# A change to a kernel

A Trainium2 kernel in Tile. Each change is traced through the code before it is run; then its result is given, and at the end why.

## The inputs

From the reference program:

~~~python
D_MODEL = 4096
BATCH = 1
SEQ = 256
DEPTH = 1
D_MIX = D_MODEL
HEAD_DIM = 128
W_A = 3 * D_MIX // 8
W_B = 5 * D_MIX // 16
W_C = D_MIX - W_A - W_B
H_A = W_A // HEAD_DIM
H_B = W_B // HEAD_DIM
CONV_WIDTH = 31
CHUNK = 128
POOL_WINDOWS = (2, 4, 8, 16)
N_POOL_GROUPS = len(POOL_WINDOWS)
C_GROUP = W_C // N_POOL_GROUPS
EPS = 1e-6
COL_WIDTHS = (W_A, W_A, W_A, W_B, W_B, W_B, W_C, W_C)
P_IN = 3 * W_A + 3 * W_B + 2 * W_C
SPLITS = (W_A, 2 * W_A, 3 * W_A, 3 * W_A + W_B, 3 * W_A + 2 * W_B, 3 * W_A + 3 * W_B, 3 * W_A + 3 * W_B + W_C)
kernel_name = "hybrid_conv_gmlp_pool_parallel_heads"
_first_inputs = setup_inputs
_narrow_inputs = setup_inputs
_drawn_inputs = setup_inputs
def setup_inputs(seed: int = 0) -> dict:
    key = jax.random.key(seed)
    ks = jax.random.split(key, 20)
    f32 = jnp.float32
    nrm = lambda k, shape, scale: jax.random.normal(k, shape, f32) * scale
    return {
        "x": nrm(ks[0], (BATCH, SEQ, D_MODEL), 1.0),
        "norm_g": 1.0 + nrm(ks[1], (DEPTH, D_MODEL), 0.02),
        "w_in": nrm(ks[2], (DEPTH, D_MODEL, P_IN), D_MODEL ** -0.5),
        "conv_w": nrm(ks[3], (DEPTH, CONV_WIDTH, W_A), CONV_WIDTH ** -0.5),
        "conv_b": nrm(ks[4], (DEPTH, W_A), 0.02),
        "a_ln_g": 1.0 + nrm(ks[5], (DEPTH, W_A), 0.02),
        "a_ln_b": nrm(ks[6], (DEPTH, W_A), 0.02),
        "a_pw": nrm(ks[7], (DEPTH, W_A, W_A), W_A ** -0.5),
        "b_ln_g": 1.0 + nrm(ks[8], (DEPTH, W_B), 0.02),
        "b_ln_b": nrm(ks[9], (DEPTH, W_B), 0.02),
        "b_ws": nrm(ks[10], (DEPTH, H_B, CHUNK, CHUNK), CHUNK ** -0.5),
        "b_bias": 1.0 + nrm(ks[11], (DEPTH, H_B, CHUNK), 0.02),
        "c_w": nrm(ks[12], (DEPTH, N_POOL_GROUPS, C_GROUP, C_GROUP), C_GROUP ** -0.5),
        "c_scale": 1.0 + nrm(ks[13], (DEPTH, W_C), 0.1),
        "w_out": nrm(ks[14], (DEPTH, D_MIX, D_MODEL), D_MIX ** -0.5),
        "final_g": 1.0 + nrm(ks[15], (D_MODEL,), 0.02),
    }
def setup_inputs(seed=0):
    import zlib
    import numpy as np
    out = dict(_first_inputs(seed))
    spreads = {}
    factors = {'norm_g': 4.441,
     'conv_b': 33.108,
     'a_ln_g': 64.0,
     'a_ln_b': 64.0,
     'b_ln_g': 44.379,
     'b_ln_b': 40.729,
     'b_bias': 31.315,
     'final_g': 7.997,
     'c_scale': 4.339}
    for name, (base, spread) in spreads.items():
        noise = np.random.default_rng([zlib.crc32(name.encode()), seed]).standard_normal(out[name].shape)
        drawn = base * np.exp(spread * noise) if base else spread * noise
        out[name] = __import__('jax').numpy.asarray(drawn.astype(out[name].dtype))
    for name, factor in factors.items():
        out[name] = (out[name] * factor).astype(out[name].dtype)
    return out
def setup_inputs(seed=0):
    out = dict(_narrow_inputs(seed))
    wider = {'a_ln_g': 8.74,
     'a_ln_b': 9.02,
     'b_ln_g': 5.36,
     'b_ln_b': 5.35,
     'b_bias': 5.15,
     'c_scale': 5.21,
     'final_g': 3.18}
    for name, times in wider.items():
        mean = out[name].mean()
        out[name] = (mean + times * (out[name] - mean)).astype(out[name].dtype)
    return out
def setup_inputs(seed=0):
    import zlib
    import numpy as np
    out = dict(_drawn_inputs(seed))
    spreads = {}
    factors = {}
    for name, (base, spread) in spreads.items():
        noise = np.random.default_rng([zlib.crc32(name.encode()), seed]).standard_normal(out[name].shape)
        drawn = base * np.exp(spread * noise) if base else spread * noise
        out[name] = __import__('jax').numpy.asarray(drawn.astype(out[name].dtype))
    for name, factor in factors.items():
        out[name] = (out[name] * factor).astype(out[name].dtype)
    return out
~~~

## The kernel

This version passes the check below.

~~~python
from collections import deque
from contextlib import ExitStack
import numpy as np
import concourse.bass as bass
import concourse.tile as tile
from concourse import mybir
from concourse._compat import with_exitstack
F32 = mybir.dt.float32
F32R = mybir.dt.float32r
AF = mybir.ActivationFunctionType
ALU = mybir.AluOpType
PSUM = bass.MemoryType.PSUM
P = 128
D = 4096
S = 256
W_A, W_B, W_C = 1536, 1280, 1280
TA, TB, TC = W_A // P, W_B // P, W_C // P
KT = D // P
TAPS = 31
PAD = TAPS - 1
CPAD = 16
POOL_WINDOWS = (2, 4, 8, 16)
EPS = 1e-6
GELU_C = 0.044715
GELU_S = 1.5957691216057308
SUB = 1024
HELD = 5
TOKENS_AT = 28
WARM = 10
ISSUE_ORDER = mybir.DependencyInfo(mybir.DependencyClass.NoSync, mybir.DependencyReason.DATA)
OFF = np.cumsum([0, W_A, W_A, W_A, W_B, W_B, W_B, W_C, W_C])
FIRST = [(n, int(OFF[i]) + m * P, 4, m) for m in range(0, TA, 4) for n, i in (("a_val", 0), ("a_glu", 1))]
V_COL = int(OFF[4])
V_CHUNKS = [(0, 512), (512, 512), (1024, 256)]
REST = [
    ("b_u", int(OFF[3]), TB, 0),
    ("b_gate", int(OFF[5]), TB, 0),
    ("c_in", int(OFF[6]), TC, 0),
    ("c_gate", int(OFF[7]), TC, 0),
    ("a_gate", int(OFF[2]), TA, 0),
]
def tiles_of(sections):
    return [(name, first + i, col + i * P) for name, col, n, first in sections for i in range(n)]
def groups_of(sections):
    t = tiles_of(sections)
    return [t[i : i + 4] for i in range(0, len(t), 4)]
C_BLOCKS = {0: [0, 1, 2], 1: [0, 1, 2], 2: [0, 1, 2, 3, 4], 3: [2, 3, 4], 4: [2, 3, 4]}
C_PIECES = [[0, 1], [2], [3, 4]]
FIRST_X = [2, 4, 4, 4, 6, 6, 6]
FIRST_W = [[512, 512, 1024], [1024, 1024], [1024, 1024]]
C_GROUP = W_C // len(POOL_WINDOWS)
PAIRED = [5, 6, 7, 8, 9, 10, 11, 13]
ORDER = [0, 5, 1, 6, 2, 7, 8, 3, 9, 4, 10, 11, 12, 13, 14, 15]
LAST_ORDER = [0, 5, 1, 6, 2, 7, 8, 3, 9, 10, 4, 11, 13, 12, 14, 15]
PN = 0
PCW = PN + KT
PCB = PCW + TA * TAPS
PLG = PCB + TA
PLB = PLG + TA
PCS = PLB + TA
NPAR = PCS + TC
@with_exitstack
def trunk(ctx: ExitStack, tc: tile.TileContext, x, xt, params, w1, wv, w2, w_pw, w_c, w_o, wst, bbias, blg, blb, fg, out):
    nc = tc.nc
    const = ctx.enter_context(tc.tile_pool(name="const", bufs=1))
    acts = ctx.enter_context(tc.tile_pool(name="acts", bufs=1))
    ctx.enter_context(tc.tile_pool(name="edge", bufs=1, side="right")).tile([P, 96], F32, name="edge")
    ring = ctx.enter_context(tc.tile_pool(name="ring", bufs=1, side="right"))
    front_ctx = ExitStack()
    weights = {"raw": front_ctx.enter_context(tc.tile_pool(name="raws", bufs=1, side="right")), "bufs": 4, "more": None, "at": 0}
    gate = front_ctx.enter_context(tc.tile_pool(name="gate", bufs=1, side="right"))
    ps = ctx.enter_context(tc.tile_pool(name="ps", bufs=1, space=PSUM))
    turns = {"acc": deque((1, 2, 3, 4, 6, 8)), "aux": deque((5, 7))}
    def bank(i):
        return ps.tile([P, 512], F32, tag=f"q{i}", name=f"q{i}", bufs=1)
    def in_turn(kind):
        turns[kind].rotate(-1)
        return bank(turns[kind][-1])
    def raw_tile(name):
        return weights["raw"].tile([P, 2048], F32, tag="raw", name=name, bufs=weights["bufs"])
    def f32(ap):
        return ap.bitcast(F32)
    CREDIT = 1100
    urgent, slow = deque(), deque()
    credit, clock, asleep, last_split, last_load = [0], [0], {}, [], []
    def traced():
        return nc.cur_bb.bb.instructions
    def step(q, task):
        at = len(traced())
        try:
            n = next(task)
            if n < 0:
                asleep[task] = clock[0] - n
            else:
                credit[0] -= n
        except StopIteration:
            q.remove(task)
        if q is slow and last_split:
            for ins in traced()[at:]:
                if ins.engine == mybir.EngineType.DVE:
                    tc.add_manual_dep(ins, last_split[0].name, ISSUE_ORDER, reason="no sooner than its share")
    def run_one():
        for q in (urgent, slow):
            for task in q:
                if asleep.get(task, 0) <= clock[0]:
                    step(q, task)
                    return True
                if q is urgent:
                    break
        return False
    def run_beside():
        clock[0] += 1
        credit[0] = min(credit[0] + CREDIT, 2 * CREDIT)
        while credit[0] > 0 and run_one():
            pass
    def finish(task):
        while task in slow:
            step(slow, task)
    def finish_all():
        while urgent or slow:
            clock[0] += 1
            run_one()
    def ew(n, mode=1):
        return int(65 + n / 0.96 / mode)
    def ew3(n):
        return int(130 + n / 0.96)
    E = ew(S)
    WAIT = -3
    AHEAD = 2
    pending = deque()
    def use_next():
        hi, lo, use = pending.popleft()
        use(hi, lo)
    def feed(hi, lo, use):
        pending.append((hi, lo, use))
        if len(pending) > AHEAD:
            use_next()
    def drain():
        while pending:
            use_next()
    class Source:
        def __init__(self, ap, order=None):
            self.ap, self.at = ap, 0
            self.order = deque(order or [])
        def load(self, n, parts=None):
            t = raw_tile("w_raw")
            at = 0
            if self.order:
                self.at = self.order.popleft() * P * 2048
            for w in parts or [n]:
                src = self.ap[self.at : self.at + P * w].rearrange("(p n) -> p n", p=P)
                nc.sync.dma_start(out=t[:, at : at + w], in_=src)
                if last_load:
                    tc.add_manual_dep(traced()[-1], last_load[0].name, ISSUE_ORDER, reason="in the order of use")
                last_load[:] = traced()[-1:]
                self.at += P * w
                at += w
            return t
    def split(raw, parts=1):
        n = raw.shape[-1]
        weights["at"] += 1
        if weights["more"] and weights["at"] % HELD < HELD - 3:
            pool, bufs = weights["more"], HELD - 3
        else:
            pool, bufs = ring, 3
        hi, lo = [pool.tile([P, SUB], F32R, tag=t, name=f"w_{t}", bufs=bufs) for t in ("hi", "lo")]
        for i in range(parts):
            w = slice(i * n // parts, (i + 1) * n // parts)
            nc.scalar.copy(out=hi[:, w], in_=raw[:, w])
            nc.vector.tensor_tensor(out=lo[:, w], in0=raw[:, w], in1=f32(hi[:, w]), op=ALU.subtract)
        last_split[:] = traced()[-1:]
        return hi, lo
    def stream(source, n_k, width, use):
        nk = SUB // width
        per = 2 * nk
        for k0 in range(0, n_k, per):
            raw = source.load(per * width)
            for j in range(0, per, nk):
                hi, lo = split(raw[:, j * width : (j + nk) * width])
                feed(
                    hi.rearrange("p (k w) -> p k w", k=nk),
                    lo.rearrange("p (k w) -> p k w", k=nk),
                    lambda h, l, k=k0 + j: use(k, nk, h, l),
                )
                run_beside()
    par = const.tile([P, NPAR], F32, name="par")
    nc.scalar.dma_start(out=par[:, :KT], in_=params[:, :KT])
    src_w1, src_wv, src_w2 = Source(w1), Source(wv), Source(w2)
    ones = const.tile([P, P], F32, name="ones")
    nc.gpsimd.memset(ones, 1.0)
    ident = const.tile([P, P], F32, name="ident")
    nc.gpsimd.memset(ident, 0.0)
    nc.gpsimd.affine_select(
        out=ident, in_=ident, compare_op=ALU.not_equal, fill=1.0, base=0, pattern=[[-1, P]], channel_multiplier=1
    )
    recip = const.tile([P, CPAD], F32, name="recip")
    for t in range(CPAD):
        nc.gpsimd.memset(recip[:, t : t + 1], 1.0 / (t + 1))
    r_tok = const.tile([P, 2], F32, name="r_tok")
    bias = const.tile([P, TB], F32, name="bias")
    tmp_ctx = ExitStack()
    tmp = tmp_ctx.enter_context(tc.tile_pool(name="tmp", bufs=1))
    def small(name, shape, bufs=2):
        return tmp.tile(shape, F32, tag=name, name=name, bufs=bufs)
    def rsqrt(out_ap, a, n, tag):
        s = small(f"{tag}_s", [P, n], 1)
        nc.scalar.activation(out=s, in_=a, func=AF.Sqrt)
        y = small(f"{tag}_y", [P, n], 1)
        nc.vector.reciprocal(out=y, in_=s)
        nc.vector.tensor_tensor(out=s, in0=y, in1=y, op=ALU.mult)
        nc.vector.tensor_tensor(out=s, in0=s, in1=a, op=ALU.mult)
        nc.vector.tensor_scalar(out=s, in0=s, scalar1=-0.5, scalar2=1.5, op0=ALU.mult, op1=ALU.add)
        nc.vector.tensor_tensor(out=out_ap, in0=y, in1=s, op=ALU.mult)
    warm_ps = in_turn("aux")
    for _ in range(WARM):
        nc.tensor.matmul(warm_ps[:, :P], lhsT=ones, rhs=ones, start=True, stop=True)
    warm = const.tile([P, 1], F32, name="warm")
    nc.scalar.activation(out=warm, in_=ones[:, :1], func=AF.Sigmoid)
    def act_tile():
        return acts.tile([P, 2, 2, P], F32R, tag="act", name="act", bufs=KT)
    def by_token(ap):
        return ap.rearrange("p (c t) -> p c t", c=2)
    def to_act(src, scale=None):
        t = act_tile()
        src = by_token(src)
        if scale is None:
            nc.scalar.copy(out=t[:, :, 0], in_=src)
            nc.vector.tensor_tensor(out=t[:, :, 1], in0=src, in1=f32(t[:, :, 0]), op=ALU.subtract)
        else:
            nc.scalar.activation(out=t[:, :, 0], in_=src, func=AF.Copy, scale=scale)
            nc.vector.scalar_tensor_tensor(
                out=t[:, :, 1], in0=src, scalar=scale, in1=f32(t[:, :, 0]), op0=ALU.mult, op1=ALU.subtract
            )
        return t
    xhl = []
    def load_xt(k0, n):
        raw = raw_tile("x_raw")
        src = xt[k0 * P * S : (k0 + n) * P * S].rearrange("(p n) -> p n", p=P)
        nc.sync.dma_start(out=raw[:, : n * S], in_=src)
        for j in range(n):
            k = k0 + j
            xhl.append(to_act(raw[:, j * S : (j + 1) * S], par[:, PN + k : PN + k + 1]))
    def turned(rows, m):
        ps = in_turn("aux")
        for c in range(2):
            nc.tensor.transpose(ps[:, c * P : (c + 1) * P], rows[:, c, m * P : (m + 1) * P], ident)
        return ps[:, :S]
    def token_factors():
        ssq = small("ssq_x", [P, 2, 2], 1)
        for c in range(2):
            for h in range(2):
                raw = raw_tile("x_rows")
                nc.sync.dma_start(out=raw, in_=x[c * P : (c + 1) * P, h * 2048 : (h + 1) * 2048])
                nc.scalar.activation(out=raw, in_=raw, func=AF.Square, accum_out=ssq[:, c, h : h + 1])
                yield -2
        a = small("a_x", [P, 2], 1)
        nc.vector.tensor_tensor(out=a, in0=ssq[:, :, 0], in1=ssq[:, :, 1], op=ALU.add)
        nc.vector.tensor_scalar(out=a, in0=a, scalar1=1.0 / D, scalar2=EPS, op0=ALU.mult, op1=ALU.add)
        yield -1
        rsqrt(r_tok, a, 2, "rv")
        yield -1
    def rows_product(ps, c, hi, lo, act, i, w0, w, f, l):
        hi, lo = [a[:, i, w0 : w0 + w] if len(a.shape) == 3 else a[:, i] for a in (hi, lo)]
        nc.tensor.matmul(ps[:, :w], lhsT=act[:, c, 0], rhs=hi, start=f, stop=False)
        nc.tensor.matmul(ps[:, :w], lhsT=act[:, c, 0], rhs=lo, start=False, stop=False)
        nc.tensor.matmul(ps[:, :w], lhsT=act[:, c, 1], rhs=hi, start=False, stop=l)
    def project_rows(source, rhs, w, evacuate, done=None):
        acc = []
        n_k = len(rhs)
        def use(k0, nk, hi, lo):
            for c in range(2):
                if k0 == 0:
                    acc.append(in_turn("acc"))
                for i in range(nk):
                    k = k0 + i
                    rows_product(acc[c], c, hi, lo, rhs[k], i, 0, w, k == 0, k == n_k - 1)
            if k0 + nk == n_k:
                evacuate(acc)
            if done:
                done(k0 + nk)
        stream(source, n_k, w, use)
    mid_ctx = ExitStack()
    mid = mid_ctx.enter_context(tc.tile_pool(name="mid", bufs=1))
    c_a = mid.tile([P, TA, S], F32, name="c_a")
    u_b = mid.tile([P, 2, W_B], F32, name="u_b")
    v = mid.tile([P, 2, W_B], F32, tag="m2", name="v")
    ws_sb = gate.tile([P, W_B], F32, tag="m3", name="ws_sb")
    h_a = gate.tile([P, TA, PAD + S], F32, tag="m1", name="h_a")
    late, tasks = {}, {}
    nc.gpsimd.memset(h_a[:, :, :PAD], 0.0)
    def r_of(c):
        return r_tok[:, c : c + 1]
    def normed(out_ap, pss, o, w):
        for c in range(2):
            nc.scalar.activation(out=out_ap[:, c], in_=pss[c][:, o : o + w], func=AF.Copy, scale=r_of(c))
    def sigmoid_of(z, **kw):
        s = small("s", [P, 512], 5)[:, : z.shape[-1]]
        nc.scalar.activation(out=s, in_=z, func=AF.Sigmoid, **kw)
        return s
    def to_channels(rows, out_of, n):
        for m in range(0, n, 2):
            ps = in_turn("aux")
            for i in range(2):
                for c in range(2):
                    at = (2 * i + c) * P
                    nc.tensor.transpose(ps[:, at : at + P], rows[:, c, (m + i) * P : (m + i + 1) * P], ident)
            yield 0
            nc.scalar.copy(out=out_of(m), in_=ps.rearrange("p (m t) -> p m t", m=2))
            yield 0
    def post_val(pss, col, o, w):
        late["hv"] = small("hv", [P, 2, 512], 1)
        normed(late["hv"], pss, o, w)
        yield 0
    def post_glu(pss, col, o, w):
        hv = late["hv"]
        for c in range(2):
            s = sigmoid_of(pss[c][:, o : o + w], scale=r_of(c))
            yield 0
            nc.vector.tensor_tensor(out=hv[:, c], in0=hv[:, c], in1=s, op=ALU.mult)
            yield ew(w)
        yield -1
        first = col // P
        yield from to_channels(hv, lambda m: h_a[:, first + m : first + m + 2, PAD:], w // P)
        slow.append(conv_a(first))
    def gelu(z, n):
        q = small("s", [P, 512], 5)[:, :n]
        nc.scalar.activation(out=q, in_=z, func=AF.Square)
        yield 0
        nc.vector.tensor_scalar(out=q, in0=q, scalar1=GELU_C, scalar2=1.0, op0=ALU.mult, op1=ALU.add)
        nc.vector.tensor_tensor(out=q, in0=q, in1=z, op=ALU.mult)
        yield ew(n, 2) + ew(n)
        nc.scalar.activation(out=q, in_=q, func=AF.Sigmoid, scale=GELU_S)
        yield 0
        nc.vector.tensor_tensor(out=z, in0=z, in1=q, op=ALU.mult)
        yield ew(n)
    def post_u(pss, col, o, w):
        normed(u_b[:, :, col : col + w], pss, o, w)
        yield 0
        for c in range(2):
            yield from gelu(u_b[:, c, col : col + w], w)
    def post_v(pss, col, o, w):
        normed(v[:, :, col : col + w], pss, o, w)
        yield 0
        for c in range(2):
            yield from gelu(v[:, c, col : col + w], w)
        if col + w == W_B:
            slow.appendleft(norm_v())
    def silu(out_ap, ps, c):
        s = sigmoid_of(ps, scale=r_of(c))
        yield 0
        nc.vector.scalar_tensor_tensor(
            out=s if out_ap is None else out_ap, in0=ps, scalar=r_of(c), in1=s, op0=ALU.mult, op1=ALU.mult
        )
        yield ew3(ps.shape[-1])
        return s
    def post_b_gate(pss, col, o, w):
        for c in range(2):
            s = yield from silu(None, pss[c][:, o : o + w], c)
            z = u_b[:, c, col : col + w]
            nc.vector.tensor_tensor(out=z, in0=z, in1=s, op=ALU.mult)
            yield ew(w)
    def post_c_in(pss, col, o, w):
        if "c" not in late:
            finish(tasks["mix"])
            late["c"] = mid.tile([P, TC, CPAD + S], F32, tag="m2", name="c_in")
            late["c_gate"] = gate.tile([P, 2, W_C], F32, tag="m3", name="c_gate")
            nc.gpsimd.memset(late["c"][:, :, :CPAD], 0.0)
        rows = small("hv", [P, 2, 512], 1)
        normed(rows[:, :, :w], pss, o, w)
        yield -1
        first = col // P
        yield from to_channels(rows, lambda m: late["c"][:, first + m : first + m + 2, CPAD:], w // P)
        if col + w == W_C:
            tasks["pool"] = pool_c()
            slow.append(tasks["pool"])
    def post_c_gate(pss, col, o, w):
        for c in range(2):
            yield from silu(late["c_gate"][:, c, col : col + w], pss[c][:, o : o + w], c)
    def post_a_gate(pss, col, o, w):
        if "a_gate" not in late:
            late["a_gate"] = gate.tile([P, 2, W_A], F32, tag="m1", name="a_gate")
        for c in range(2):
            yield from silu(late["a_gate"][:, c, col : col + w], pss[c][:, o : o + w], c)
    POST = {
        "a_val": post_val,
        "a_glu": post_glu,
        "b_u": post_u,
        "b_v": post_v,
        "b_gate": post_b_gate,
        "c_in": post_c_in,
        "c_gate": post_c_gate,
        "a_gate": post_a_gate,
    }
    def sections_of(group):
        out = []
        for name, m, _ in group:
            if out and out[-1][0] == name:
                out[-1][2] += P
            else:
                out.append([name, m * P, P])
        return out
    def evacuate_in(chunk):
        def evacuate(pss):
            while len(urgent) > 3:
                clock[0] += 1
                run_one()
            o = 0
            for name, col, w in chunk:
                urgent.append(POST[name](pss, col, o, w))
                o += w
        return evacuate
    def conv_a(first):
        for m0 in (first, first + 2):
            for j in range(TAPS):
                for m in (m0, m0 + 1):
                    w = par[:, PCW + m * TAPS + j : PCW + m * TAPS + j + 1]
                    src = h_a[:, m, j : j + S]
                    if j == 0:
                        nc.vector.tensor_scalar(
                            out=c_a[:, m], in0=src, scalar1=w, scalar2=par[:, PCB + m : PCB + m + 1], op0=ALU.mult, op1=ALU.add
                        )
                    else:
                        nc.vector.scalar_tensor_tensor(
                            out=c_a[:, m], in0=src, scalar=w, in1=c_a[:, m], op0=ALU.mult, op1=ALU.add
                        )
                yield 2 * ew3(S)
        if first + 4 == TA:
            tasks["norm_a"] = norm_a()
            slow.append(tasks["norm_a"])
    def over_channels(acc):
        ps = in_turn("aux")
        nc.tensor.matmul(ps[:, :S], lhsT=ones, rhs=acc, start=True, stop=True)
        return ps[:, :S]
    def norm_a():
        acc = small("ln_acc", [P, S], 1)
        nc.vector.tensor_tensor(out=acc, in0=c_a[:, 0], in1=c_a[:, 1], op=ALU.add)
        yield E
        for m in range(2, TA):
            nc.vector.tensor_tensor(out=acc, in0=acc, in1=c_a[:, m], op=ALU.add)
            yield E
        yield WAIT
        ps = over_channels(acc)
        yield WAIT
        mu = small("ln_mu", [P, S], 1)
        nc.scalar.activation(out=mu, in_=ps, func=AF.Copy, scale=1.0 / W_A)
        yield E
        acc2 = small("ln_acc", [P, S], 1)
        for m in range(TA):
            nc.vector.tensor_tensor(out=c_a[:, m], in0=c_a[:, m], in1=mu, op=ALU.subtract)
            yield E
            s = acc2 if m == 0 else small("s", [P, 512], 5)[:, :S]
            nc.scalar.activation(out=s, in_=c_a[:, m], func=AF.Square)
            yield E
            if m:
                nc.vector.tensor_tensor(out=acc2, in0=acc2, in1=s, op=ALU.add)
        yield WAIT
        ps = over_channels(acc2)
        yield WAIT
        a = small("ln_mu", [P, S], 1)
        nc.scalar.activation(out=a, in_=ps, func=AF.Copy, scale=1.0 / W_A, bias=EPS)
        yield E
        rs = small("ln_rs", [P, S], 1)
        rsqrt(rs, a, S, "ra")
        yield 6 * E
        for m in range(TA):
            g, b = par[:, PLG + m : PLG + m + 1], par[:, PLB + m : PLB + m + 1]
            z = c_a[:, m]
            nc.vector.tensor_tensor(out=z, in0=z, in1=rs, op=ALU.mult)
            nc.vector.tensor_scalar(out=z, in0=z, scalar1=g, scalar2=b, op0=ALU.mult, op1=ALU.add)
            s = sigmoid_of(z)
            yield E + ew(S, 2)
            nc.vector.tensor_tensor(out=z, in0=z, in1=s, op=ALU.mult)
            yield E
    def norm_v():
        stats = small("bn", [P, 2, len(V_CHUNKS), nc.vector.BN_STATS_DIM], 1)
        mv = small("bn_mv", [P, 2, 2], 1)
        for c in range(2):
            for i, (c0, w) in enumerate(V_CHUNKS):
                nc.vector.bn_stats(out=stats[:, c, i], in_=v[:, c, c0 : c0 + w])
                yield ew(w)
            nc.vector.bn_aggr(out=mv[:, c], in_=stats[:, c])
            yield E // 4
        a = small("bn_a", [P, 2], 1)
        nc.vector.tensor_scalar(out=a, in0=mv[:, :, 1], scalar1=EPS, scalar2=None, op0=ALU.add)
        rs = small("bn_rs", [P, 2], 1)
        rsqrt(rs, a, 2, "rv")
        yield WAIT
        for c0, w in V_CHUNKS:
            gb = {}
            for name, src in (("g", blg), ("b", blb)):
                t = small("gb", [P, 512], 2)
                nc.sync.dma_start(out=t[:, :w], in_=src[c0 : c0 + w].partition_broadcast(P))
                gb[name] = t[:, :w]
            yield 0
            for c in range(2):
                z = v[:, c, c0 : c0 + w]
                nc.vector.scalar_tensor_tensor(out=z, in0=z, scalar=mv[:, c, 0:1], in1=gb["g"], op0=ALU.subtract, op1=ALU.mult)
                yield ew3(w)
                nc.vector.scalar_tensor_tensor(out=z, in0=z, scalar=rs[:, c : c + 1], in1=gb["b"], op0=ALU.mult, op1=ALU.add)
                yield ew3(w)
    def mix_b():
        for h in range(TB):
            at = slice(h * P, (h + 1) * P)
            ps = in_turn("aux")
            nc.tensor.matmul(ps[:, :S], lhsT=ws_sb[:, at], rhs=v[:, :, at], start=True, stop=True)
            yield -2
            z = u_b[:, :, at]
            nc.vector.scalar_tensor_tensor(
                out=z, in0=by_token(ps[:, :S]), scalar=bias[:, h : h + 1], in1=z, op0=ALU.add, op1=ALU.mult
            )
            yield ew3(S)
    def pool_c():
        c = late["c"]
        for m in range(TC):
            halves = [(0, P, (m * P) // C_GROUP)]
            if (m * P) // C_GROUP != (m * P + P - 1) // C_GROUP:
                halves = [(0, 64, (m * P) // C_GROUP), (64, P, (m * P + 64) // C_GROUP)]
            src = c[:, m]
            sums = [src]
            for lvl in range(max(g for _, _, g in halves) + 1):
                step = 1 << lvl
                s = small(f"win{lvl % 2}", [P, CPAD + S], 1)
                nc.vector.tensor_tensor(out=s[:, step:], in0=sums[-1][:, step:], in1=sums[-1][:, : CPAD + S - step], op=ALU.add)
                nc.gpsimd.memset(s[:, :step], 0.0)
                yield E
                sums.append(s)
                for p0, p1, g in halves:
                    if g == lvl:
                        w = POOL_WINDOWS[g]
                        fix = small("fix", [P, CPAD], 2)
                        nc.vector.tensor_tensor(
                            out=fix[p0:p1, : w - 1], in0=s[p0:p1, CPAD : CPAD + w - 1], in1=recip[p0:p1, : w - 1], op=ALU.mult
                        )
                        nc.vector.tensor_tensor(
                            out=c[p0:p1, m, CPAD : CPAD + w - 1],
                            in0=fix[p0:p1, : w - 1],
                            in1=c[p0:p1, m, CPAD : CPAD + w - 1],
                            op=ALU.subtract,
                        )
                        nc.vector.scalar_tensor_tensor(
                            out=c[p0:p1, m, CPAD + w - 1 :],
                            in0=s[p0:p1, CPAD + w - 1 :],
                            scalar=1.0 / w,
                            in1=c[p0:p1, m, CPAD + w - 1 :],
                            op0=ALU.mult,
                            op1=ALU.subtract,
                        )
                        yield E + 150
    load_xt(0, FIRST_X[0])
    first = groups_of(FIRST)
    def first_group():
        acc = [in_turn("acc") for _ in range(2)]
        def use(k0, nk, hi, lo):
            order = [(i, c) for i in range(nk) for c in range(2)]
            for i, c in order:
                rows_product(acc[c], c, hi, lo, xhl[k0 + i], i, 0, 512, k0 + i == 0, k0 + i == KT - 1)
            if k0 + nk == KT:
                evacuate_in(sections_of(first[0]))(acc)
        at = FIRST_X[0]
        pieces = deque(FIRST_X[1:])
        for k0 in range(0, KT, 4):
            raw = src_w1.load(2048, FIRST_W[k0 // 4] if k0 // 4 < len(FIRST_W) else None)
            if pieces:
                load_xt(at, pieces[0])
                at += pieces.popleft()
            for j in (0, 2):
                hi, lo = split(raw[:, j * 512 : (j + 2) * 512], parts=2 if k0 + j == 0 else 1)
                feed(
                    hi.rearrange("p (k w) -> p k w", k=2),
                    lo.rearrange("p (k w) -> p k w", k=2),
                    lambda h, l, k=k0 + j: use(k, 2, h, l),
                )
                run_beside()
            if k0 == TOKENS_AT:
                nc.sync.dma_start(out=par[:, KT:], in_=params[:, KT:])
                nc.sync.dma_start(out=bias, in_=bbias.rearrange("(h p) -> p h", p=P), allow_slow_non_contiguous=True)
                urgent.append(token_factors())
    first_group()
    for group in first[1:]:
        project_rows(src_w1, xhl, 512, evacuate_in(sections_of(group)))
    nc.sync.dma_start(out=ws_sb, in_=wst)
    ws3 = ws_sb.rearrange("q (h p) -> q h p", p=P)
    nc.gpsimd.affine_select(
        out=ws3, in_=ws3, compare_op=ALU.is_ge, fill=0.0, base=0, pattern=[[0, TB], [1, P]], channel_multiplier=-1
    )
    for c0, w in V_CHUNKS:
        project_rows(src_wv, xhl, w, evacuate_in([("b_v", c0, w)]))
    hl = {}
    def convert(k_done):
        while len(hl) < k_done:
            i = len(hl)
            if i < TC:
                if i == 0:
                    finish(tasks["pool"])
                hl[i] = to_act(late["c"][:, i, CPAD:])
            elif i < TC + TA:
                if i == TC:
                    finish(tasks["norm_a"])
                hl[i] = to_act(c_a[:, i - TC])
            else:
                hl[i] = to_act(turned(u_b, i - TA - TC))
            credit[0] -= E
    rest = groups_of(REST)
    for gi, group in enumerate(rest):
        if gi == 5:
            tasks["mix"] = mix_b()
            slow.append(tasks["mix"])
        project_rows(src_w2, xhl, 512, evacuate_in(sections_of(group)), convert if gi == len(rest) - 1 else None)
    drain()
    def finish_urgent():
        while urgent:
            clock[0] += 1
            run_one()
    finish_urgent()
    assert not slow
    mid_ctx.close()
    tmp_ctx.close()
    def back(**kw):
        return ctx.enter_context(tc.tile_pool(bufs=1, reuse_waits="tile", **kw))
    sums = back(name="sums")
    combos = [sums.tile([P, 3, 2, P], F32R, name=f"combo{i}") for i in range(len(PAIRED))]
    d_hl, h_hl = [[hl[i] for i in r] for r in (range(TC), range(TC, TC + TA))]
    y_hl = {i: hl[TA + TC + i] for i in range(TB)}
    def scratch(name):
        return sums.tile([P, 4, 512], F32, tag="sums", name=name, bufs=2)
    def convert_pair(rows, m, k, scale=lambda i: 1.0):
        ps = in_turn("aux")
        for at, (i, c) in enumerate(((0, 1), (0, 0), (1, 0), (1, 1))):
            nc.tensor.transpose(ps[:, at * P : (at + 1) * P], rows[:, c, (m + i) * P : (m + i + 1) * P], ident)
        yield 0
        full = scratch("a_full").rearrange("p b n -> p (b n)").rearrange("p (b t) -> p b t", t=P)
        for i in range(2):
            src = by_token(ps[:, i * S : (i + 1) * S])
            nc.scalar.activation(out=full[:, 3 * i : 3 * i + 2], in_=src, func=AF.Copy, scale=scale(m + i))
        yield 0
        nc.vector.tensor_tensor(out=full[:, 2:6:3], in0=full[:, :1].broadcast_to([P, 2, P]), in1=full[:, 1:5:3], op=ALU.subtract)
        nc.vector.tensor_tensor(out=full[:, 6], in0=full[:, 1], in1=full[:, 5], op=ALU.subtract)
        nc.vector.tensor_tensor(out=full[:, 7], in0=full[:, 3], in1=full[:, 6], op=ALU.subtract)
        y_hl[k], y_hl[k + 1] = act_tile(), act_tile()
        parts = ((y_hl[k], full[:, 1:3]), (y_hl[k + 1], full[:, 3:5]), (combos[PAIRED.index(k // 2)], full[:, 5:8]))
        for t, src in parts:
            nc.scalar.copy(out=t[:, :, 0], in_=src)
        yield E + 2 * ew(P)
        for t, src in parts:
            nc.vector.tensor_tensor(out=t[:, :, 1], in0=src, in1=f32(t[:, :, 0]), op=ALU.subtract)
        yield 2 * E + ew(3 * P)
    def convert_a(m0, m1):
        for m in range(m0, m1, 2):
            k = TB + TC + m
            if k // 2 in PAIRED:
                yield from convert_pair(late["a_gate"], m, k)
                continue
            for i in range(2):
                y_hl[k + i] = to_act(turned(late["a_gate"], m + i))
                yield E
    def convert_c(m0, m1):
        for m in range(m0 // 2 * 2, m1 // 2 * 2, 2):
            yield from convert_pair(late["c_gate"], m, TB + m, lambda i: par[:, PCS + i : PCS + i + 1])
    def load_c(half, g):
        at = half * P * 2176
        raw = raw_tile("w_raw")
        t = raw[:, : 3 * C_GROUP].rearrange("p (k n) -> p k n", k=3)
        own = w_c[at + g * P * 1408 : at + g * P * 1408 + P * 768].rearrange("(p m k n) -> p m k n", p=P, m=2, k=3)
        shared = w_c[at + P * 768 : at + P * 1408].rearrange("(p k n) -> p k n", p=P, k=5)
        for m in range(2):
            nc.sync.dma_start(out=t[:, :, g * 64 + m * P : g * 64 + (m + 1) * P], in_=own[:, m])
        nc.sync.dma_start(out=t[:, :, (1 - g) * 256 : (1 - g) * 256 + 64], in_=shared[:, 2 * g : 2 * g + 3, g * 64 : g * 64 + 64])
        return raw[:, : 3 * C_GROUP]
    def use_c(hi, lo, half, g):
        at = (2 * half + g) * C_GROUP
        for c in range(2):
            ps = in_turn("acc")
            for i in range(3):
                rows_product(ps, c, hi, lo, d_hl[5 * half + 2 * g + i], i, 0, C_GROUP, i == 0, i == 2)
            z = late["c_gate"][:, c, at : at + C_GROUP]
            nc.vector.tensor_tensor(out=z, in0=z, in1=ps[:, :C_GROUP], op=ALU.mult)
        credit[0] -= 2 * ew(C_GROUP)
        urgent.append(convert_c(5 * half + 2 * g, 5 * half + (2, 5)[g]))
    for half in range(2):
        for g in range(2):
            hi, lo = [t[:, : 3 * C_GROUP].rearrange("p (k n) -> p k n", k=3) for t in split(load_c(half, g))]
            feed(hi, lo, lambda h, l, half=half, g=g: use_c(h, l, half, g))
            run_beside()
    def evacuate_pw(c0):
        def evacuate(pss):
            for c in range(2):
                z = late["a_gate"][:, c, c0 : c0 + 512]
                nc.vector.tensor_tensor(out=z, in0=z, in1=pss[c], op=ALU.mult)
            credit[0] -= 2 * ew(512)
            urgent.append(convert_a(c0 // P, c0 // P + 4))
        return evacuate
    src_pw = Source(w_pw)
    weights["more"] = back(name="more")
    for c0 in range(0, W_A, 512):
        project_rows(src_pw, h_hl, 512, evacuate_pw(c0))
    outp = fin = xn = ssq = None
    def branches_done():
        nonlocal outp, fin, xn, ssq
        finish_all()
        assert len(y_hl) == KT
        front_ctx.close()
        weights.update(raw=back(name="raws2"), bufs=3)
        outp = back(name="outp")
        xn = outp.tile([P, 2, D], F32, name="xn")
        fin = back(name="fin")
        ssq = fin.tile([P, 2, 9], F32, name="ssq")
        nc.scalar.activation(out=ssq[:, 0, 8:9], in_=ones[:, :1], func=AF.Sqrt)
    LAST = D - 512
    fg_bc = {}
    def load_rows(c0):
        at = len(traced())
        fg_bc[c0] = outp.tile([P, 512], F32, tag="fg", name="fg_bc", bufs=2)
        nc.sync.dma_start(out=fg_bc[c0], in_=fg[c0 : c0 + 512].partition_broadcast(P))
        nc.sync.dma_start(out=xn[:, :, c0 : c0 + 512], in_=x[:, c0 : c0 + 512].rearrange("(c p) d -> p c d", p=P))
        for ins in traced()[at:]:
            if ins.engine == mybir.EngineType.SP:
                tc.add_manual_dep(ins, last_load[0].name, ISSUE_ORDER, reason="behind the weights")
    def add_rows(c, ps, c0, w, i):
        z = xn[:, c, c0 : c0 + w]
        nc.vector.tensor_tensor(out=z, in0=ps, in1=z, op=ALU.add)
        nc.scalar.activation(out=ps, in_=z, func=AF.Square, accum_out=ssq[:, c, i : i + 1])
        return z
    def rows_done(c, ps, c0):
        z = add_rows(c, ps, c0, 512, c0 // 512)
        nc.vector.tensor_tensor(out=z, in0=z, in1=fg_bc[c0], op=ALU.mult)
    def product(q, a, w, j, f, l):
        hi, lo = [t[:, j * 512 : (j + 1) * 512] for t in w]
        nc.tensor.matmul(q, lhsT=a[:, 0], rhs=hi, start=f, stop=False)
        nc.tensor.matmul(q, lhsT=a[:, 0], rhs=lo, start=False, stop=False)
        nc.tensor.matmul(q, lhsT=a[:, 1], rhs=hi, start=False, stop=l)
    PLAIN = [[2, 3], [4, 8]]
    def paired_columns(g, last=False):
        q, begun, left, held = {}, set(), {}, []
        for p in range(KT // 2):
            for i in (1, 5, 6, 7, 2, 3, 4) if p in PAIRED else (2, 4, 3, 8):
                left[i] = left.get(i, 0) + (1 if p in PAIRED else 2)
        order = LAST_ORDER if last else ORDER
        final_pair = [p for p in order if p in PAIRED][-1]
        holds = [(p, h) for p in order for h in range(2)][-HELD:] if last else []
        def into(i, a, w, j):
            if i not in q:
                q[i] = bank(i)
            left[i] -= 1
            product(q[i], a, w, j, i not in begun, left[i] == 0)
            begun.add(i)
        def plain(p, h, w):
            if (p, h) in holds:
                held.append((p, h, w))
            for c in range(1 if held else 2):
                for j in range(2):
                    into(PLAIN[c][h], y_hl[2 * p + j][:, c], w, j)
                if p == order[-1] and not held:
                    rows_done(c, q[PLAIN[c][h]], (g + h) * 512)
        def seven(p, products, w):
            i = PAIRED.index(p)
            k, l = y_hl[2 * p], y_hl[2 * p + 1]
            for j, n in enumerate(products):
                a = {1: k[:, 0], 2: l[:, 0], 3: combos[i][:, 2], 4: l[:, 1], 5: combos[i][:, 0], 6: combos[i][:, 1], 7: k[:, 1]}[n]
                into(n, a, w, j)
            if p == final_pair and products == (6, 4):
                between()
        def between():
            s = scratch("c_sums")
            v, y = s[:, 0], s[:, 1]
            x11, x12 = [xn[:, 0, (g + h) * 512 : (g + h + 1) * 512] for h in range(2)]
            x21, x22 = [xn[:, 1, (g + h) * 512 : (g + h + 1) * 512] for h in range(2)]
            nc.scalar.copy(out=v, in_=q[1])
            nc.vector.tensor_tensor(out=x11, in0=q[1], in1=x11, op=ALU.add)
            nc.vector.tensor_tensor(out=v, in0=q[6], in1=v, op=ALU.subtract)
            nc.vector.tensor_tensor(out=y, in0=q[5], in1=v, op=ALU.add)
            nc.vector.tensor_tensor(out=v, in0=q[7], in1=v, op=ALU.add)
            nc.vector.tensor_tensor(out=x22, in0=q[7], in1=x22, op=ALU.add)
            nc.vector.tensor_tensor(out=x21, in0=x21, in1=v, op=ALU.subtract)
            nc.vector.tensor_tensor(out=x12, in0=x12, in1=y, op=ALU.add)
            nc.vector.tensor_tensor(out=x22, in0=x22, in1=y, op=ALU.add)
        for n, p in enumerate(order):
            if g == 0 and n == 2:
                branches_done()
            if n == 4:
                load_rows(g * 512)
                load_rows((g + 1) * 512)
            raw = raw_tile("w_raw")
            for h in range(2):
                at = ((g + h) * 8 + p // 2) * P * 2048
                src = w_o[at : at + P * 2048].rearrange("(p n) -> p n", p=P)
                nc.sync.dma_start(out=raw[:, h * 1024 : (h + 1) * 1024], in_=src[:, (p % 2) * 1024 : (p % 2 + 1) * 1024])
                tc.add_manual_dep(traced()[-1], last_load[0].name, ISSUE_ORDER, reason="in the order of use")
                last_load[:] = traced()[-1:]
            if p not in PAIRED:
                for h in range(2):
                    feed(*split(raw[:, h * 1024 : (h + 1) * 1024]), lambda a, b, p=p, h=h: plain(p, h, (a, b)))
                    run_beside()
                continue
            w = raw.rearrange("p (b n) -> p b n", b=4)
            s = scratch("w_sums")
            w57 = s[:, :2]
            nc.vector.tensor_tensor(out=w57, in0=w[:, 0::3], in1=w[:, 2:3].broadcast_to([P, 2, 512]), op=ALU.add)
            feed(*split(raw[:, :1024]), lambda a, b, p=p: seven(p, (1, 2), (a, b)))
            run_beside()
            nc.vector.tensor_tensor(out=s[:, 2], in0=s[:, 0], in1=w[:, 3], op=ALU.add)
            nc.vector.tensor_tensor(out=s[:, 3], in0=s[:, 2], in1=w[:, 1], op=ALU.add)
            feed(*split(raw[:, 1536:]), lambda a, b, p=p: seven(p, (3,), (a, b)))
            run_beside()
            flat = s.rearrange("p b n -> p (b n)")
            feed(*split(flat[:, :1024]), lambda a, b, p=p: seven(p, (5, 7), (a, b)))
            feed(*split(flat[:, 1024:]), lambda a, b, p=p: seven(p, (6, 4), (a, b)))
        if not last:
            return
        drain()
        rows_done(0, q[2], D - 1024)
        mean = mean_so_far(0, 7)
        add_rows(0, q[3], LAST, 512, 7)
        finish_rows(0, mean, 7, [512, 1024, 512, 1024, 512, 512])
        for h in range(2):
            parts = [(p, w) for p, i, w in held if i == h]
            out_q = q[PLAIN[1][h]]
            for p, w in parts:
                for j in range(2):
                    product(out_q, y_hl[2 * p + j][:, 1], w, j, False, p == parts[-1][0] and j == 1)
            if h == 0:
                rows_done(1, out_q, D - 1024)
        mean = mean_so_far(1, 7)
        add_rows(1, out_q, LAST, 512, 7)
        finish_rows(1, mean, 7, [512, 1024, 1024, 1024, 512])
    def mean_so_far(c, n):
        a = fin.tile([P, 1], F32, tag="fin_a", name="fin_a", bufs=2)
        nc.vector.tensor_reduce(out=a, in_=ssq[:, c, :n], axis=mybir.AxisListType.X, op=ALU.add)
        nc.vector.tensor_scalar(out=a, in0=a, scalar1=1.0 / D, scalar2=EPS, op0=ALU.mult, op1=ALU.add)
        return a
    def finish_rows(c, mean, i, pieces):
        a, y, s = [fin.tile([P, 1], F32, tag=f"fin_{n}", name=f"fin_{n}", bufs=2) for n in "mys"]
        nc.vector.tensor_scalar(out=a, in0=ssq[:, c, i : i + 1], scalar1=1.0 / D, scalar2=mean, op0=ALU.mult, op1=ALU.add)
        nc.scalar.activation(out=s, in_=a, func=AF.Sqrt)
        nc.vector.reciprocal(out=y, in_=s)
        nc.vector.tensor_scalar(out=s, in0=y, scalar1=y, scalar2=a, op0=ALU.mult, op1=ALU.mult)
        nc.vector.tensor_scalar(out=s, in0=s, scalar1=-0.5, scalar2=1.5, op0=ALU.mult, op1=ALU.add)
        nc.vector.tensor_tensor(out=y, in0=y, in1=s, op=ALU.mult)
        at = 0
        for i, w in enumerate(pieces):
            z = xn[:, c, at : at + w]
            if c == 0 and i in (1, 3):
                nc.scalar.activation(out=z, in_=z, func=AF.Copy, scale=y)
            elif at < LAST:
                nc.vector.tensor_scalar_mul(z, z, y)
            else:
                nc.vector.scalar_tensor_tensor(out=z, in0=z, scalar=y, in1=fg_bc[LAST], op0=ALU.mult, op1=ALU.mult)
            nc.sync.dma_start(out=out[c * P : (c + 1) * P, at : at + w], in_=z)
            at += w
    for g in range(0, 8, 2):
        paired_columns(g, g == 6)
def _blocks(w, width, per):
    k = w.shape[0] // P
    return w.reshape(k // per, per, P, width).transpose(0, 2, 1, 3).reshape(-1)
def _stationary(w, groups):
    return [_blocks(np.concatenate([w[:, c : c + P] for _, _, c in g], axis=1), P * len(g), 2048 // (P * len(g))) for g in groups]
def _layout(inputs):
    a = {k: np.asarray(v) for k, v in inputs.items()}
    x = np.ascontiguousarray(a["x"][0])
    xt = x.T.reshape(KT, P, S)
    pieces, at = [], 0
    for n in FIRST_X:
        pieces.append(xt[at : at + n].transpose(1, 0, 2).reshape(-1))
        at += n
    def cols(v):
        return v.reshape(-1, P).T
    params = np.concatenate(
        [
            cols(a["norm_g"][0]),
            a["conv_w"][0].reshape(TAPS, TA, P).transpose(2, 1, 0).reshape(P, TA * TAPS),
            cols(a["conv_b"][0]),
            cols(a["a_ln_g"][0]),
            cols(a["a_ln_b"][0]),
            cols(a["c_scale"][0]),
        ],
        axis=1,
    )
    w_in, w_out, pw, cw = a["w_in"][0], a["w_out"][0], a["a_pw"][0], a["c_w"][0]
    cblocks = []
    for half in range(2):
        full = np.zeros((640, 640), cw.dtype)
        for g in range(2):
            full[g * 320 : (g + 1) * 320, g * 320 : (g + 1) * 320] = cw[2 * half + g]
        for piece in C_PIECES:
            b = [full[k * P : (k + 1) * P, m * P : (m + 1) * P] for m in piece for k in C_BLOCKS[m]]
            cblocks.append(np.concatenate(b, axis=1).reshape(-1))
    w1 = _stationary(w_in, groups_of(FIRST))
    w1_first = []
    for i, parts in enumerate(FIRST_W):
        block = w1[0][i * P * 2048 : (i + 1) * P * 2048].reshape(P, 2048)
        w1_first += [c.reshape(-1) for c in np.split(block, np.cumsum(parts)[:-1], axis=1)]
    w1_first.append(w1[0][len(FIRST_W) * P * 2048 :])
    order = np.concatenate([np.arange(W_A, D), np.arange(W_A)])
    w_o = w_out[order]
    return {
        "x": x,
        "xt": np.concatenate(pieces),
        "params": np.ascontiguousarray(params),
        "w1": np.concatenate(w1_first + w1[1:]),
        "wv": np.concatenate([_blocks(w_in[:, V_COL + c0 : V_COL + c0 + w], w, 2048 // w) for c0, w in V_CHUNKS]),
        "w2": np.concatenate(_stationary(w_in, groups_of(REST))),
        "w_pw": np.concatenate([_blocks(pw[:, g : g + 512], 512, 4) for g in range(0, W_A, 512)]),
        "w_c": np.concatenate(cblocks),
        "w_o": np.concatenate([_blocks(w_o[:, c : c + 512], 512, 4) for c in range(0, D, 512)]),
        "wst": np.ascontiguousarray(a["b_ws"][0].transpose(2, 0, 1).reshape(P, TB * P)),
        "bbias": np.ascontiguousarray(a["b_bias"][0].reshape(-1)),
        "blg": np.ascontiguousarray(a["b_ln_g"][0]),
        "blb": np.ascontiguousarray(a["b_ln_b"][0]),
        "fg": np.ascontiguousarray(a["final_g"]),
    }
def kernel(**inputs):
    import concourse.bacc as _bacc
    from concourse.bass_utils import run_bass_kernel_spmd as _run
    nc = _bacc.Bacc("TRN2", target_bir_lowering=False, num_devices=1)
    arrays, args = {}, []
    for name, a in _layout(inputs).items():
        arrays[f"in_{name}_dram"] = a
        args.append(nc.dram_tensor(f"in_{name}_dram", a.shape, mybir.dt.from_np(a.dtype), kind="ExternalInput").ap())
    args.append(nc.dram_tensor("out_0_dram", (S, D), F32, kind="ExternalOutput").ap())
    with tile.TileContext(nc) as tc:
        trunk(tc, *args)
    r = _run(nc, [arrays], core_ids=[0])
    return r.results[0]["out_0_dram"].reshape(1, S, D)
~~~

## The check

Each version is built for the chip and then run in the instruction-level simulator with its race detector on. The run must end, and the outputs must be finite and agree with the reference within bounds. A version can fail by a data race, a semaphore race, a deadlock, NaN or inf, wrong values, a read of memory that it has not written, or a refusal by the build. The simulator fills memory that was never written with NaN and refuses most reads of bytes that still belong to an earlier tile. Tile gives a tile its slot at its first write; tiles of one tag take their slots in the order in which the code first writes them, while other ready work may be reordered; a deadlock over slots is found when the kernel is built.

## Change 1, to the kernel above

~~~diff
--- before.py
+++ after.py
@@ -715,13 +715,13 @@
         for ins in traced()[at:]:
             if ins.engine == mybir.EngineType.SP:
                 tc.add_manual_dep(ins, last_load[0].name, ISSUE_ORDER, reason="behind the weights")
-    def add_rows(c, ps, c0, w, i):
+    def add_rows(c, ps, c0, w, i, minus=False):
         z = xn[:, c, c0 : c0 + w]
-        nc.vector.tensor_tensor(out=z, in0=ps, in1=z, op=ALU.add)
+        nc.vector.tensor_tensor(out=z, in0=ps, in1=z, op=ALU.subtract if minus else ALU.add)
         nc.scalar.activation(out=ps, in_=z, func=AF.Square, accum_out=ssq[:, c, i : i + 1])
         return z
-    def rows_done(c, ps, c0):
-        z = add_rows(c, ps, c0, 512, c0 // 512)
+    def rows_done(c, ps, c0, minus=False):
+        z = add_rows(c, ps, c0, 512, c0 // 512, minus)
         nc.vector.tensor_tensor(out=z, in0=z, in1=fg_bc[c0], op=ALU.mult)
     def product(q, a, w, j, f, l):
         hi, lo = [t[:, j * 512 : (j + 1) * 512] for t in w]
@@ -729,8 +729,13 @@
         nc.tensor.matmul(q, lhsT=a[:, 0], rhs=lo, start=False, stop=False)
         nc.tensor.matmul(q, lhsT=a[:, 1], rhs=hi, start=False, stop=l)
     PLAIN = [[2, 3], [4, 8]]
+    seeded = {}
+    def seed(i, c, c0):
+        seeded[i] = bank(i)
+        nc.scalar.copy(out=seeded[i], in_=xn[:, c, c0 : c0 + 512])
     def paired_columns(g, last=False):
-        q, begun, left, held = {}, set(), {}, []
+        q, begun, left, held = dict(seeded), set(seeded), {}, []
+        seeded.clear()
         for p in range(KT // 2):
             for i in (1, 5, 6, 7, 2, 3, 4) if p in PAIRED else (2, 4, 3, 8):
                 left[i] = left.get(i, 0) + (1 if p in PAIRED else 2)
@@ -750,7 +755,9 @@
                 for j in range(2):
                     into(PLAIN[c][h], y_hl[2 * p + j][:, c], w, j)
                 if p == order[-1] and not held:
-                    rows_done(c, q[PLAIN[c][h]], (g + h) * 512)
+                    rows_done(c, q[PLAIN[c][h]], (g + h) * 512, (c, h) == (1, 0) and g > 0)
+                    if not last:
+                        seed(PLAIN[c][h], c, (g + 2 + h) * 512)
         def seven(p, products, w):
             i = PAIRED.index(p)
             k, l = y_hl[2 * p], y_hl[2 * p + 1]
@@ -760,10 +767,18 @@
             if p == final_pair and products == (6, 4):
                 between()
         def between():
+            x11, x12 = [xn[:, 0, (g + h) * 512 : (g + h + 1) * 512] for h in range(2)]
+            x21, x22 = [xn[:, 1, (g + h) * 512 : (g + h + 1) * 512] for h in range(2)]
+            if g > 0:
+                nc.scalar.copy(out=x21, in_=q[1])
+                nc.scalar.copy(out=x11, in_=q[1])
+                nc.vector.tensor_tensor(out=x21, in0=q[6], in1=x21, op=ALU.subtract)
+                nc.vector.tensor_tensor(out=x12, in0=q[5], in1=x21, op=ALU.add)
+                nc.vector.tensor_tensor(out=x21, in0=q[7], in1=x21, op=ALU.add)
+                nc.vector.tensor_tensor(out=x22, in0=q[7], in1=x12, op=ALU.add)
+                return
             s = scratch("c_sums")
             v, y = s[:, 0], s[:, 1]
-            x11, x12 = [xn[:, 0, (g + h) * 512 : (g + h + 1) * 512] for h in range(2)]
-            x21, x22 = [xn[:, 1, (g + h) * 512 : (g + h + 1) * 512] for h in range(2)]
             nc.scalar.copy(out=v, in_=q[1])
             nc.vector.tensor_tensor(out=x11, in0=q[1], in1=x11, op=ALU.add)
             nc.vector.tensor_tensor(out=v, in0=q[6], in1=v, op=ALU.subtract)
@@ -777,8 +792,8 @@
             if g == 0 and n == 2:
                 branches_done()
             if n == 4:
-                load_rows(g * 512)
-                load_rows((g + 1) * 512)
+                for c0 in range(g * 512 + (1024 if g else 0), min(D, (g + 4) * 512), 512):
+                    load_rows(c0)
             raw = raw_tile("w_raw")
             for h in range(2):
                 at = ((g + h) * 8 + p // 2) * P * 2048
@@ -818,7 +833,7 @@
                 for j in range(2):
                     product(out_q, y_hl[2 * p + j][:, 1], w, j, False, p == parts[-1][0] and j == 1)
             if h == 0:
-                rows_done(1, out_q, D - 1024)
+                rows_done(1, out_q, D - 1024, True)
         mean = mean_so_far(1, 7)
         add_rows(1, out_q, LAST, 512, 7)
         finish_rows(1, mean, 7, [512, 1024, 1024, 1024, 512])
~~~

### Trace

1. The hunks, in order.
 - `add_rows` and `rows_done` gain `minus`: VectorE forms `ps - z` in place of `ps + z`. They touch a PSUM bank and `xn`.
 - `seeded` and `seed(i, c, c0)`: a new tile of tag `q{i}` (bufs=1), written by a ScalarE copy from `xn`.
 - The head of `paired_columns`: `q` and `begun` start from `seeded`, which is then cleared.
 - `plain`: passes the minus flag for (c, h) = (1, 0) when g > 0, and calls `seed` for banks 2, 4, 3 and 8 unless last.
 - `between`: for g > 0 it writes `xn` blocks from banks 1, 5, 6 and 7 without reading the old `xn` and without scratch.
 - `load_rows` at n == 4: a prefetch of the next group; tag `fg`, bufs=2.
 - The tail of the last group: `rows_done(1, out_q, D - 1024, True)`.

2. Algebra of `between`. Before: v = P6 - P1, y = P5 + v, x11 += P1, x12 += y, x21 -= P7 + v, x22 += P7 + y. After, for g > 0: x21 = P1, x11 = P1, x21 = P6 - P1 = v, x12 = P5 + v = y, x21 = P7 + v, x22 = P7 + y. With x seeded in banks 2, 3, 4 and 8, the sums are q2 + x11, q3 + x12, q4 - x21 and q8 + x22. The minus belongs to (1, 0) only, which is what `(c, h) == (1, 0) and g > 0` says. In the last group the h == 0 row of c = 1 passes True and LAST passes none. The signs agree, provided that the seeds are in the banks.

3. Legality. Each VectorE instruction in the new branch has one PSUM input and one SBUF input, so the limit of one PSUM tensor input holds. The seed is an fp32 ScalarE write into PSUM, which the Trainium skill's PSUM page allows.

4. Written bits. Would a matmul with start=False add onto a ScalarE seed? The PSUM page says that ScalarE writes neither set nor clear the bits, and that matmul writes leave them set. Bank 2's earlier group wrote all 512 columns of all 128 partitions, so the bits are set and the first matmul would add. The idea holds for a seed that sits in the bank which the next group uses.

5. The prefetch. g=0 loads c0 = 0, 512, 1024, 1536; g=2 loads 2048, 2560; g=4 loads 3072, 3584; g=6 has range(4096, 4096) and loads nothing. Every column comes in once, before the seed that reads it in the code. Does the third `fg_bc` tile, with two slots, block the weights? It waits for `fg_bc[0]`, last used in `rows_done(1, ..., 0)` at the end of g=0. The weight loads of n = 4..15 are chained to `last_load`, which only weight loads update, so no edge from that load holds them, and other ready work may pass a load that waits for a slot. This closes on that reordering.

6. When does `seeded` get filled, and when is it read? `feed` keeps two uses pending: `if len(pending) > AHEAD: use_next()` with AHEAD = 2. `ORDER` ends 14, 15, and neither is in `PAIRED`, so the last four feeds of g=0 are (14,0), (14,1), (15,0), (15,1). After the last one, `pending` holds (15,0) and (15,1). `drain()` stands after `if not last: return`, so it does not run at the end of g=0. The loop then calls `paired_columns(2)`.

7. On entry for g=2, `q, begun = dict(seeded), set(seeded)` runs while (15,0) and (15,1) of g=0 are still pending. `seed` is called only from `plain` at `p == order[-1]`, so `seeded` is empty. `q` is {} and `begun` is an empty set. The copy is a snapshot, so later entries do not reach it.

8. First trip of g=2, p = 0, plain. The feed of h=0 pops g=0's (15,0): `rows_done` on banks 2 and 4, then `seed(2, 0, 1024)` and `seed(4, 1, 1024)`. The feed of h=1 pops (15,1) and seeds 3 and 8. Call the seed tile of bank 2 tile A. It is in `seeded`, not in g=2's `q`.

9. Next trip, n = 1, p = 5 (paired). Its feeds pop g=2's own (0,0), then (0,1). `into(2, ...)` finds `i not in q`, so `q[i] = bank(i)` makes a second tile B of tag `q2`, and its first matmul has start=True because 2 is not in `begun`. Group 2 therefore uses B, and A's seed is not what it accumulates onto. Banks 3, 4 and 8 go the same way.

10. Entry for g=4. Now `seeded` holds the tiles seeded in step 8, A among them; `dict(seeded)` gives them to g=4 and `begun` contains 2, 3, 4 and 8. When g=4's (0,0) is used, `into(2, ...)` issues matmuls into A with start=False. So A has accessors in g=4, while B, the next tile of the same one-buffer tag, was first written in g=2.

11. Can the slot be passed from A to B? A is first written before B in code order, so A takes the single slot of `q2`. B gets it only when A is released, and a release depends on all accessors of the tile: the matmuls of g=4 and the `rows_done` that ends g=4. Thus B's first matmul in g=2 waits for matmuls of g=4.

12. Can g=4's matmuls run first? They read `hi` and `lo` tiles made by `split`, of tags with 3 buffers in `ring` and 2 in `more`. The tiles of g=2's p = 0 are earlier tiles of those tags, read by g=2's `plain(0, 0)` through the matmul into B. They are released only after that matmul. The many splits of g=2 lie between them and g=4's tiles, and five slots cannot hold them all. So g=4's weights wait for g=2's matmuls into B, these wait for A's release, and that waits for g=4's matmuls: a cycle over slots.

13. Is there an escape by reordering? The tiles of one tag are first written in code order, so neither B before A nor g=4's weights before g=2's is possible. The cycle is independent of timing.

14. Were the slots to pass somehow, the values would be wrong: g=2's `between` overwrites `xn` without adding the old x, and B holds no x, so the residual of columns 1024..2047 is lost. That comes after the build and ranks second.

15. Weighing. The algebra, operands, bits and prefetch hold. The snapshot of `seeded` is taken two uses too early, which leaves the seed tile of each of four banks open across a whole group behind a later tile of the same single slot. The forecast is a deadlock over slots, found when the kernel is built; wrong values would be next.

Verdict before the run: it deadlocks (chance of passing: 3 in 100).

### Result

The version deadlocked.

~~~text
DeadlockException: Deadlock detected!
Tile q2_8705 (needed by I-8706, InstMatmult from kernel.py::728) is waiting for a slot of tag 'q2' (without tag= or offset=, a tile's tag is its name) of pool 'ps' (bufs=1); all of that tag's slots are held by q2_8657.
Tile q4_8712 (needed by I-8713, InstMatmult from kernel.py::728) is waiting for a slot of tag 'q4' (without tag= or offset=, a tile's tag is its name) of pool 'ps' (bufs=1); all of that tag's slots are held by q4_8668.
Tile q3_8725 (needed by I-8726, InstMatmult from kernel.py::728) is waiting for a slot of tag 'q3' (without tag= or offset=, a tile's tag is its name) of pool 'ps' (bufs=1); all of that tag's slots are held by q3_8683.
Tile q8_8732 (needed by I-8733, InstMatmult from kernel.py::728) is waiting for a slot of tag 'q8' (without tag= or offset=, a tile's tag is its name) of pool 'ps' (bufs=1); all of that tag's slots are held by q8_8694.
Tile fg_bc_8839 (needed by I-8840, InstDMACopy from kernel.py::713) is waiting for a slot of tag 'fg' of pool 'outp' (bufs=2); all of that tag's slots are held by fg_bc_8163, fg_bc_8166.
Tile w_hi_8750 (needed by I-8752, InstTensorCopy from kernel.py::169) is waiting for a slot of tag 'hi' of pool 'more' (bufs=2); all of that tag's slots are held by w_hi_8644, w_hi_8670.
Tile w_hi_8788 (needed by I-8790, InstTensorCopy from kernel.py::169) is waiting for a slot of tag 'hi' of pool 'ring' (bufs=3); all of that tag's slots are held by w_hi_8701, w_hi_8721, w_hi_8772.
Tile w_raw_8868 (needed by I-8869, InstDMACopy from kernel.py::801) is waiting for a slot of tag 'raw' of pool 'raws2' (bufs=3); all of that tag's slots are held by w_raw_8757, w_raw_8783, w_raw_8845.
If the tiles on a line above must be live at the same time, raise bufs= for their tag or give some of them another tag.
  line 934, in kernel: with tile.TileContext(nc) as tc:
~~~

## Trying a fix

Steps 6 to 12 found it. The message shows seed tiles q2_8657, q4_8668, q3_8683 and q8_8694 holding the slots that q2_8705, q4_8712, q3_8725 and q8_8732 need. A repair must look the seeds up at a bank's first use, after the pending uses have written them.

~~~diff
--- before.py
+++ after.py
@@ -735,6 +735,5 @@
         nc.scalar.copy(out=seeded[i], in_=xn[:, c, c0 : c0 + 512])
     def paired_columns(g, last=False):
-        q, begun, left, held = dict(seeded), set(seeded), {}, []
-        seeded.clear()
+        q, begun, left, held = {}, set(), {}, []
         for p in range(KT // 2):
             for i in (1, 5, 6, 7, 2, 3, 4) if p in PAIRED else (2, 4, 3, 8):
@@ -745,5 +744,9 @@
         def into(i, a, w, j):
             if i not in q:
-                q[i] = bank(i)
+                if i in seeded:
+                    q[i] = seeded.pop(i)
+                    begun.add(i)
+                else:
+                    q[i] = bank(i)
             left[i] -= 1
             product(q[i], a, w, j, i not in begun, left[i] == 0)
~~~

The two pending uses run in the first trip of the next group and seed all four banks; its own first use comes one trip later and takes them, so no second tile stands behind a seed. The new risk is that seeds now really accumulate with start=False, resting on the written bits, and that the rewritten signs in between become live. The fg loads wait only for uses at each group's end. Both look sound, so a pass is likely. Chance of passing: 88 in 100.

The patched version stopped with an error in the simulator.

~~~text
RuntimeError: I-8705: start=False matmul into q2_8657 outside an open accumulation group in that PSUM bank (none started, already stopped, or the data belongs to another group): missing start=True?
~~~

### A second try, on top of the first

The build passes, so the slot cycle is gone; the first try fell short on a second fault that the cycle hid. I-8705, a start=False matmul, goes into q2_8657, the seed tile of bank 2. The use (15,0) of g=0 ends that bank's group: into passes `left[i] == 0` as stop. Then seed fills the new tile with `nc.scalar.copy`, which opens no group, and into skips start because 2 is in begun. Step 4 weighed only the written bits; the simulator also requires an open accumulation group. Banks 3, 4 and 8 share the slip, and all four go through seed. The repair must open the group with the seed itself: the Trainium skill's PSUM page sends a nonzero seed through the PE as an identity matmul with first_mm. `ident` is in const and still live.

~~~diff
--- before.py
+++ after.py
@@ -733,5 +733,5 @@
     def seed(i, c, c0):
         seeded[i] = bank(i)
-        nc.scalar.copy(out=seeded[i], in_=xn[:, c, c0 : c0 + 512])
+        nc.tensor.matmul(seeded[i], lhsT=ident, rhs=xn[:, c, c0 : c0 + 512], start=True, stop=False)
     def paired_columns(g, last=False):
         q, begun, left, held = {}, set(), {}, []
~~~

The seed is now the first matmul of the group that the later start=False products continue and the last one stops, so the group is open and no longer rests on old bits. It fills 512 fp32 columns, one bank, and both operands are fp32, as in over_channels. New risks are an fp32 matmul opening a group of float32r products, and the signs in between, not yet tested by a run that reached the outputs. Neither looks wrong. Chance of passing: 87 in 100.

The patched version passed the check.

The pass confirms that reading the seeds at first use removes the slot cycle, and that the seeded sums agree within bounds; it was not run on a chip. The patch cures the fault and keeps the seeding, prefetch and shorter `between`. It gives up the ScalarE copy for twelve fp32 identity matmuls in all on TensorE. "The repair must open the group with the seed itself" is too strong: the page also allows adding the seed after evacuation. The first try's "A repair must look the seeds up at a bank's first use" is too strong as well: a `drain()` before `dict(seeded)` is taken would run the two pending uses, so the copy would hold all four seeds.

## Why change 1 failed

Tile's rule decides the deadlock: with bufs=1 a slot passes on only after every accessor of its tile. Before the change each group made its own tiles of these banks and finished with them before the next group's own uses, so the late run of the pending uses was harmless.

The second fault falls under a rule of the simulator: in this kernel a start=False matmul that would add onto what its bank holds needs an open accumulation group there that holds this data. By the Trainium skill's PSUM page the chip goes by the written bits, which the earlier matmuls leave set and ScalarE does not change, so there the first product would have added onto the copied seed. The refusal is the checker's, though the page too advises sending any seed other than 0 through the PE or adding it after evacuation. The identity matmul cures the fault for the check, while also removing the reliance on old bits. Before the change each bank's group opened with start=True.

On a chip. The build stops while the instructions are being ordered, so no program exists and nothing reaches a chip.

The trace in hindsight. The forecast of a deadlock was right, and by the right cause: steps 6 to 12, with step 7's empty copy against the pending uses deciding it. The message names the four bank tags and `hi` in both pools, as steps 9, 11 and 12 predicted; it also names `raw`, which the trace did not mention.

Step 4 settled the written bits but left out the simulator's demand for an open group. The first try's run refused the ScalarE seed on that ground, so step 15's "bits hold" was not enough for the check.

Step 5 agrees with the message. `fg_bc_8839` is numbered far behind `fg_bc_8163` and `fg_bc_8166`, so it is g=2's load of column 2048, and the two holders are g=0's tiles of columns 1024 and 1536, whose last use is at the stalled end of g=2. Those two had received their slots, so the third tile of g=0 did not stop the weights of g=0.

Step 2's signs, which it made depend on the seeds being in the banks, agree with the pass of the patched version. Step 14's lost residual was not run; in the patched version each group after the first accumulates onto its seeds.

To carry over. When state is handed from one group to the next through a deferred use queue, count how many uses are still pending when the next group copies that state, and check that a one-buffer tile so handed on is not followed by a second tile of its tag before its last use. When a PSUM tile is seeded, check also which instruction opens its accumulation group, as well as the written bits.
